# A change to a kernel

A Trainium2 kernel in Tile. Each change is traced through the code before it is run; then its result is given, and at the end why.

## The inputs

From the reference program:

~~~python
D_MODEL = 1024
BATCH = 1
SEQ = 256
DEPTH = 1
CHUNK = 64
Q_BLOCK = 128
MIX_WIDTH = D_MODEL
HG_WIDTH = MIX_WIDTH // 2
HG_HEADS = 4
HG_DK = HG_WIDTH // HG_HEADS
FOX_WIDTH = MIX_WIDTH - HG_WIDTH
FOX_HEADS = 8
FOX_DH = FOX_WIDTH // FOX_HEADS
IN_COLS = 4 * HG_WIDTH + 3 * FOX_WIDTH + FOX_HEADS
N_EXPERT_GROUPS = 4
EXPERTS_PER_GROUP = 4
N_EXPERTS = N_EXPERT_GROUPS * EXPERTS_PER_GROUP
TOP_K = 2
EXPERT_HIDDEN = D_MODEL // 2
NORM_EPS = 1e-6
NEG_INF = -1e30
DEPTH_2 = 2
RMS_EPS = 1e-6
D_FF = 2816
SSD_WIDTH = D_MODEL
SSD_HEADDIM = 64
SSD_HEADS = SSD_WIDTH // SSD_HEADDIM
SSD_GROUPS = 2
SSD_HPG = SSD_HEADS // SSD_GROUPS
SSD_STATE = 128
SSD_CONV = 5
SSD_CHUNK = 128
SSD_XBC = SSD_WIDTH + 2 * SSD_GROUPS * SSD_STATE
MLA_HEADS = 8
MLA_Q_LORA = D_MODEL // 4
MLA_KV_LORA = D_MODEL // 8
MLA_NOPE = 64
MLA_ROPE = 32
MLA_QK = MLA_NOPE + MLA_ROPE
MLA_V = 64
MLA_WIDTH = MLA_HEADS * MLA_V
ROPE_BASE = 10000.0
ATTN_BLOCK = 128
CONV_WIDTH = D_MODEL // 2
CONV_K = 3
def setup_inputs(seed=0):
    out = dict(first_inputs(seed))
    for name, value in second_inputs(seed + 1).items():
        if name != "x":
            out[name + "_2"] = value
    return out
def setup_inputs(seed=0):
    import zlib
    import numpy as np
    out = dict(_drawn_inputs(seed))
    spreads = {}
    factors = {'hg_norm': 2.831,
     'b_expert': 3.204,
     'mla_q_norm_2': 2.732,
     'mla_k_head_norm_2': 2.678,
     'b_group': 3.161}
    for name, (base, spread) in spreads.items():
        noise = np.random.default_rng([zlib.crc32(name.encode()), seed]).standard_normal(out[name].shape)
        drawn = base * np.exp(spread * noise) if base else spread * noise
        out[name] = __import__('jax').numpy.asarray(drawn.astype(out[name].dtype))
    for name, factor in factors.items():
        out[name] = (out[name] * factor).astype(out[name].dtype)
    return out
~~~

## The kernel

This version passes the check below. Parts that the changes do not touch are left out, as marked.

~~~python
import math
from contextlib import ExitStack
import numpy as np
import concourse.bacc as bacc
import concourse.bass as bass
import concourse.tile as tile
from concourse import bass_utils, mybir
F32 = mybir.dt.float32
F32R = mybir.dt.float32r
BF16 = mybir.dt.bfloat16
I32 = mybir.dt.int32
AF = mybir.ActivationFunctionType
# ... lines 13 to 15 left out
P = 128
# ... lines 17 to 20 left out
CH = 2048
# ... lines 22 to 27 left out
NMORE = 4
# ... lines 29 to 44 left out
def _colstacked(parts):
    off, outs, pos = {}, [], 0
    for name, a in parts:
        off[name] = (pos, a.shape[1])
        outs.append(a)
        pos += a.shape[1]
    return off, np.ascontiguousarray(np.concatenate(outs, axis=1))
def layout(inp):
# ... lines 53 to 66 left out
    for nm in ("ffn1", "ffn2"):
        for l in range(2):
            g, u, d = (f[f"{nm}_w_{s}_2"][l] for s in ("gate", "up", "down"))
# ... lines 70 to 72 left out
            for i in range(11):
                for j in (2 * i, 2 * i + 1):
                    ch.append(np.concatenate([gt[j], ut[j]], axis=1))
                ch.append(dn[i])
# ... lines 77 to 93 left out
    cp = [("final", _cols(f["final_norm"])), ("attn_norm", _cols(f["attn_norm"])), ("ffn_norm", _cols(f["ffn_norm"])),
# ... lines 95 to 115 left out
    rp.append(("final", f["final_norm"]))
# ... lines 117 to 120 left out
COL_SIZES = [("final", 8), ("attn_norm", 8), ("ffn_norm", 8), ("lb0", 4), ("lb1", 4), ("hg_norm", 1), ("fox_norm", 1),
# ... lines 122 to 129 left out
ROW_SIZES.append(("final", 1024))
# ... lines 131 to 138 left out
def constants():
# ... lines 140 to 150 left out
          ("inv", np.tile((10000.0 ** (-np.arange(16, dtype=np.float32) / np.float32(16))).astype(np.float32), (P, 1)))]
    c["cf"] = np.concatenate([a for _, a in fc], axis=1).astype(np.float32)
    lev = []
    for L in (1, 2, 4, 8, 16, 32, 64):
        s, t = i[:, None], i[None, :]
        lev.append(((s // (2 * L) == t // (2 * L)) & (s % (2 * L) < L) & (t % (2 * L) >= L)).astype(np.int32))
    c["lev"] = np.concatenate(lev, axis=1).astype(np.int32)
    return c
CF_OFF, CF_N = _offsets([("ident", 128), ("incl", 128), ("excl", 128), ("low", 128), ("lowi", 128),
                           ("esel", 16), ("w4", 4), ("half8", 32), ("iota", 128), ("inv", 16)])
class Weights:
    def __init__(self, sub):
        self.sub, self.hi, self.lo = sub, [], []
    def __call__(self, a, n):
        i, o = divmod(a, self.sub)
        return self.hi[i][:, o:o + n], self.lo[i][:, o:o + n]
class Kern:
    def __init__(self, tc, ctx, io):
        self.tc, self.nc, self.ctx, self.io = tc, tc.nc, ctx, io
        nc = self.nc
        ep = lambda *a, **k: ctx.enter_context(tc.tile_pool(*a, **k))
        self.const = ep(name="const", bufs=1)
        self.res = ep(name="res", bufs=1)
        self.act = ep(name="act", bufs=1)
        self.wp = ep(name="wp", bufs=1)
        self.sm = ep(name="sm", bufs=3)
        self.ps = ep(name="ps", bufs=1, space=PSUM)
        self.X = [self.res.tile([P, D], F32, name=f"X{t}") for t in range(TB)]
        self.cf = self.const.tile([P, CF_N], F32, name="cf")
        self.colt = self.const.tile([P, COL_N], F32, name="colt")
        self.rowt = self.const.tile([P, ROW_N - D], F32, name="rowt")
        with tc.high_priority(offset=100000):
# ... lines 183 to 189 stand in the diff
    def half_X(self, h):
        s = slice(h * 512, (h + 1) * 512)
        for t in range(TB):
            self.nc.sync.dma_start(self.X[t][:, s], self.io["x"][t][:, s])
    def small_inputs(self):
        nc, rows = self.nc, self.io["rows"]
        nc.sync.dma_start(self.colt[:, 24:], self.io["cols"][:, 24:])
        nc.sync.dma_start(self.cf[:, P:], self.io["cf"][:, P:])
        nc.sync.dma_start(self.rowt, bass.AP(tensor=rows.tensor, offset=rows.offset, ap=[[0, P], [1, ROW_N - D]]))
    def cfs(self, n):
        o, s = CF_OFF[n]
        return self.cf[:, o:o + s]
    def col(self, n, i=None):
        o, s = COL_OFF[n]
        return self.colt[:, o:o + s] if i is None else self.colt[:, o + i:o + i + 1]
    def row(self, n):
        o, m = ROW_OFF[n]
        return self.rowt[:, o:o + m]
    def bank(self, tag="wk", bufs=None):
        return self.ps.tile([P, 512], F32, name=tag, tag=tag, bufs=bufs or 4)
    def load(self, ap, n=CH, sub=1024, eng=None):
        nc = self.nc
        w = Weights(sub)
        with self.tc.high_priority(offset=AHEAD):
            if self.ready:
                raw = self.ready.pop(0)
            else:
                raw = self.raw()
                for a in range(0, n, sub if self.fine else n):
                    s = slice(a, a + (sub if self.fine else n))
                    nc.sync.dma_start(raw[:, s], ap[:, s])
            for a in range(0, n, sub):
                hi = self.wp.tile([P, 1024], F32R, name="hi", tag="hi", bufs=5)
                lo = self.wp.tile([P, 1024], F32R, name="lo", tag="lo", bufs=5)
                s = slice(a, a + sub)
                nc.scalar.copy(hi[:, :sub], raw[:, s])
                (eng or nc.vector).tensor_tensor(lo[:, :sub], raw[:, s], hi[:, :sub].bitcast(F32), op=OP.subtract)
# ... lines 227 to 232 stand in the diff
        nc.tensor.matmul(out, ah, bl, start=False, stop=False)
        nc.tensor.matmul(out, al, bh, start=False, stop=stop)
    def rsqrt(self, out, ss, scale, n, pool=True):
        nc = self.nc
        v = self.sm.tile([P, 32], F32, name="rsv")[:, :n]
        nc.vector.tensor_scalar(v, ss, scale, EPS, op0=OP.mult, op1=OP.add)
        if n <= 2 and pool:
            nc.gpsimd.tensor_tensor(out, v, self.nhalf[:, :n], op=OP.pow)
            return
        y = self.sm.tile([P, 32], F32, name="rsy")[:, :n]
        c = self.sm.tile([P, 32], F32, name="rsc")[:, :n]
        self.newton(out, v, y, c)
    def newton(self, out, v, y, c):
        nc = self.nc
        nc.vector.tensor_scalar(c.bitcast(I32), v.bitcast(I32), 1, None, op0=OP.logical_shift_right)
        nc.vector.tensor_scalar(y.bitcast(I32), c.bitcast(I32), -1.0, float(0x5F3759DF), op0=OP.mult, op1=OP.add)
        for i in range(3):
            nc.vector.tensor_tensor(c, y, y, op=OP.mult)
            nc.vector.scalar_tensor_tensor(c, c, -0.5, v, op0=OP.mult, op1=OP.mult)
            nc.vector.scalar_tensor_tensor(out if i == 2 else y, c, 1.5, y, op0=OP.add, op1=OP.mult)
    def urgent(self):
        return self.tc.high_priority(offset=URGENT)
    def add_to_X(self, t, n, ps, scale):
        x = self.X[t][:, n * 512:(n + 1) * 512]
        with self.urgent():
# ... lines 258 to 270 left out
    def half_parts(self, h):
        out = []
        for n in "hl":
            a = self.act.tile([P, 4, T], F32R, name=f"x{n}{h}", tag=f"x{n}{h}")
            out.append([a[:, i] for i in range(4)])
        return out
    def enter(self, h):
        gain = self.gains[0]
        if gain is None:
# ... lines 280 to 284 left out
        hi, lo = self.half_parts(h)
        xh += hi
        xl += lo
        for k, ps in self.half_T(h):
            with self.urgent():
                for j in range(2):
                    g = self.fin[:, k + j:k + j + 1] if gain == "fin" else self.col(gain, k + j)
                    s = slice(j * T, (j + 1) * T)
# ... lines 293 to 295 left out
        if h == 1:
            self.gains.pop(0)
    def inv_rms(self, pool=True):
        nc = self.nc
        ss = self.sm.tile([P, 2, TB], F32, name="ss")
        inv = self.sm.tile([P, TB], F32, name="inv")
        for n in range(2):
            for t in range(TB):
                junk = self.act.tile([P, 512], BF16, name="junk")
                nc.scalar.activation(junk, self.X[t][:, n * 512:(n + 1) * 512], AF.Square, accum_out=ss[:, n, t:t + 1])
        nc.vector.tensor_tensor(ss[:, 0], ss[:, 0], ss[:, 1], op=OP.add)
        self.rsqrt(inv, ss[:, 0], 1.0 / D, TB, pool)
        return inv
    def bcast(self, inv, pool=None):
        nc = self.nc
        ps = self.bank("acc")
        for t in range(TB):
            nc.tensor.matmul(ps[:, t * P:(t + 1) * P], inv[:, t:t + 1].to_broadcast([P, P]), self.ident,
                             start=True, stop=True)
        o = self.act.tile([P, T], F32, name="invb")
        nc.scalar.copy(o, ps[:, :T])
        return o
    def ffn(self, w, final=False):
        with self.tc.tile_pool(name="ffn", bufs=1) as fp:
            self._ffn(fp, self.io[w], final)
    def final_norm(self, fp):
        nc, rows = self.nc, self.io["rows"]
        row = fp.tile([P, D], F32, name="final")
        nc.scalar.dma_start(row, bass.AP(tensor=rows.tensor, offset=rows.offset + ROW_OFF["final"][0],
                                         ap=[[0, P], [1, D]]))
        inv = self.inv_rms()
        for t in range(TB):
            nc.vector.scalar_tensor_tensor(self.X[t], self.X[t], inv[:, t:t + 1], row, op0=OP.mult, op1=OP.mult)
        inv1 = self.inv_rms()
        nc.vector.tensor_tensor(inv, inv, inv1, op=OP.mult)
        return inv
    def _ffn(self, fp, ap, final):
        nc = self.nc
# ... lines 334 to 348 stand in the diff
                                        invb.unsqueeze(1).to_broadcast([P, 2, T]), op=OP.mult)
            else:
                nc.vector.tensor_tensor(gu[:, 0], gate[:, :T], invb, op=OP.mult)
                nc.vector.tensor_tensor(gu[:, 1], up[:, :T], invb, op=OP.mult)
            sg = fp.tile([P, T], F32, name="sg", bufs=2)
            nc.scalar.activation(sg, gu[:, 0], AF.Silu)
            h = fp.tile([P, T], F32, name="h", bufs=2)
            nc.vector.tensor_tensor(h, gu[:, 1], sg, op=OP.mult)
            hh = fp.tile([P, T], F32R, name="hh", bufs=4)
            hl = fp.tile([P, T], F32R, name="hl", bufs=4)
            nc.scalar.copy(hh, h)
            nc.vector.tensor_sub(hl, h, hh.bitcast(F32))
            return hh, hl
        def gate_up(j):
            w = self.load(ap[3 * (j // 2) + j % 2])
# ... lines 364 to 370 stand in the diff
                for t in range(TB):
                    ts = slice(t * P, (t + 1) * P)
                    if i == 10 and n == 1 and t == 1:
                        self.enter(0)
                    for j in range(2):
                        hh, hl = hs[j]
                        self.mm3(acc[t][n], hh[:, ts], hl[:, ts], *w(j * 1024 + n * 512, 512),
# ... lines 378 to 388 stand in the diff
                down(j // 2 - 1, hs[:2], acc)
                hs = hs[2:]
    def block1(self):
        self.n512 = 6
        with self.tc.tile_pool(name="blk1", bufs=1) as mp:
            self._block1(mp)
    def projA(self, w_ap, xh, xl, tag="wk", between=None):
        ps = [self.bank(tag) for _ in range(TB)]
        for c in range(2):
            w = self.load(w_ap[c])
            for k in range(4):
                kk = c * 4 + k
                for t in range(TB):
                    ts = slice(t * P, (t + 1) * P)
                    self.mm3(ps[t], xh[kk][:, ts], xl[kk][:, ts], *w(k * 512, 512), kk == 0, kk == KT - 1)
                if k % 2 and between is not None:
                    between(c * 4 + k)
        return ps
    def _block1(self, mp):
        nc, io = self.nc, self.io
        win, wout = io["win"], io["wout"]
        lev = mp.tile([P, 7 * P], I32, name="lev")
        v = mp.tile([P, TB, 512], F32, name="hv")
        self.enter(0)
        xh, xl = self.xT
# ... lines 414 to 419 left out
        self.fine = True
        ps = self.projA(win[4:6], xh, xl, "acc", between)
        self.fine = False
        with self.tc.high_priority(offset=AHEAD):
            self.small_inputs()
            nc.sync.dma_start(lev, io["lev"])
        self.setup()
        inv = self.inv_rms()
        for t in range(TB):
            nc.scalar.activation(v[:, t], ps[t], AF.Copy, scale=inv[:, t:t + 1])
        invb = self.bcast(inv)
        iv2 = invb.unsqueeze(1).to_broadcast([P, 2, T])
# ... lines 432 to 447 left out
        f = mp.tile([P, 4, T], F32, name="hf", tag="C", bufs=2)
# ... lines 449 to 453 left out
        cum = self.fox_cum(mp, xh, xl, invb)
# ... lines 455 to 478 left out
        logits, turn, values = self.fox_steps(mp, fq, fk, fv, cum, fo)
# ... lines 480 to 487 left out
        turn(0)
        def during_values(k):
            u = k // 2 + 2
            logits(u)
            turn(u - 1)
            if u % 2:
                step()
        def during_gate(k):
            if k == 1:
                turn(5)
# ... lines 498 to 504 left out
        ps = self.projA(win[12:14], xh, xl, "acc", during_values)
# ... lines 506 to 508 left out
        ps = self.projA(win[6:8], xh, xl, "acc", during_gate)
        post = []
        gates = mp.tile([P, TB, 512], F32, name="hg", tag="fq")
        for t in range(TB):
# ... lines 513 to 517 left out
            post.append(g)
        self.slots = [s for h in range(2) for s in zip(*self.half_parts(h))]
# ... lines 520 to 530 left out
        self.head_norm(mp, o, 4, P, post=post)
        acc = [[self.bank("acc") for _ in range(2)] for _ in range(TB)]
        ops = self.head_T(mp, fo, 8, 64, lambda i: self.col("fox_norm"))
        self.out_proj(acc, wout, 2, ops, True, False)
        ops = self.head_T(mp, o, 4, P, lambda i: hgn)
        def tail(n, t):
            self.add_to_X(t, n, acc[t][n], 1.0)
            self.moe_enter(n, t)
        self.out_proj(acc, wout, 0, ops, False, True, tail)
# ... lines 540 to 560 left out
    def hgrn_factors(self, mp, H, li):
# ... lines 562 to 565 left out
        C = mp.tile([P, 4, T], F32, name="C", tag="C", bufs=2)
# ... lines 567 to 574 left out
    def hgrn_scores(self, H, li, C):
        nc = self.nc
        S, SX, lev = H["S"], H["SX"], H["lev"]
        if li == 0:
# ... lines 579 to 581 left out
            nc.scalar.copy(SX.rearrange("p h q -> p (h q)"), ps)
# ... lines 583 to 592 left out
    def fox_cum(self, mp, xh, xl, invb):
# ... lines 594 to 597 left out
        nc.scalar.copy(fh, wf)
        nc.vector.tensor_sub(fl, wf, fh.bitcast(F32))
        ps = self.bank()
        for k in range(KT):
            s = slice(k * 8, (k + 1) * 8)
# ... lines 603 to 606 left out
        nc.vector.tensor_tensor(x, ps[:8, :T], invb[:8], op=OP.mult)
# ... lines 608 to 629 left out
    def fox_steps(self, mp, fq, fk, fv, cum, o):
# ... lines 631 to 637 left out
        def logits(u):
            t, n, hs = heads(u)
# ... lines 640 to 642 left out
            for j, h in enumerate(hs):
# ... lines 644 to 648 left out
            self.softmax(mp, p, ps, len(hs), 1.0)
        def turn(u):
            p = st.pop(("p", u))
            ps = self.bank()
            for i in range(4):
                s = slice(i * P, (i + 1) * P)
# ... lines 655 to 657 left out
        def values(u):
            t, n, hs = heads(u)
            pt = st.pop(("t", u))
            ps = self.bank()
            nb = t + 1
            for j, h in enumerate(hs):
# ... lines 664 to 669 left out
            self.normalise_heads(mp, pair[:, j0:j0 + len(hs), par], ps, len(hs))
        return logits, turn, values
    def more_raw(self, n):
        self.morectx = self.tc.tile_pool(name="more", bufs=1)
        self.more, self.nmore = self.morectx.__enter__(), n
    def fewer_raw(self):
        self.morectx.__exit__(None, None, None)
        self.nmore = 0
    def raw(self, more=None):
        self.turn = (self.turn + 1) % (NRAW + self.nmore)
        if more if more is not None else self.turn < self.nmore:
            return self.more.tile([P, CH], F32, name="more", tag="more", bufs=NMORE)
        return self.wp.tile([P, CH], F32, name="raw", tag="raw", bufs=NRAW)
    def prefetch(self, aps):
        out = []
        for ap in aps:
            out.append(self.raw(True))
            self.nc.sync.dma_start(out[-1], ap)
        return out
    def moe(self):
        with self.tc.tile_pool(name="moe", bufs=1) as mp:
            self._moe(mp)
    def moe_enter(self, n, t):
        nc = self.nc
        if n == 0 and t == 0:
            self.xT = self.raw().rearrange("p (k t) -> p k t", k=KT)
            self.xtok, self.rps = [], []
        if t == 0:
            self.xtok.append([self.act.tile([P, TB, 512], F32R, name=f"xt{p}{n}", tag=f"x{p}{n}") for p in "hl"])
        hi, lo = self.xtok[n]
        x = self.X[t][:, n * 512:(n + 1) * 512]
        last = n == 1 and t == 1
        def turn(n, t):
            ps = self.bank()
            for k in range(4):
                nc.tensor.transpose(ps[:, k * P:(k + 1) * P], self.X[t][:, (4 * n + k) * P:(4 * n + k + 1) * P], self.ident)
            self.evacuate(self.xT[:, 4 * n:4 * n + 4, t * P:(t + 1) * P], ps.rearrange("p (k t) -> p k t", k=4), n == t)
        def route(n, t):
            if n == 0:
                self.rps.append(self.bank())
            for k in range(4 * n, 4 * n + 4):
                nc.tensor.matmul(self.rps[t][:20, :P], self.wr[:, k], self.xT[:, k, t * P:(t + 1) * P],
                                 start=k == 0, stop=k == KT - 1)
        if n == 0 and t == 1:
            turn(0, 0)
        if n == 1 and t == 0:
            turn(0, 1)
            route(0, 0)
            route(0, 1)
        if last:
            turn(1, 0)
            route(1, 0)
            turn(1, 1)
            route(1, 1)
        with self.urgent():
            nc.scalar.copy(hi[:, t], x)
            (nc.gpsimd if last else nc.vector).tensor_tensor(lo[:, t], x, hi[:, t].bitcast(F32), op=OP.subtract)
    def _moe(self, mp):
        nc = self.nc
        with self.urgent():
# ... lines 730 to 736 stand in the diff
            self.moe_pass(mp, R, 1)
        self.ready, self.nmore = ready, NMORE
    def first_max(self, mp, name, p, also=None):
        nc = self.nc
        m = mp.tile([P, TB, 1], F32, name=name + "m")
        nc.vector.tensor_reduce(m[:, :, 0], p, axis=AX.X, op=OP.max)
        sc = mp.tile([P, TB, 4], F32, name=name + "s")
        nc.vector.tensor_tensor(sc, p, m.to_broadcast([P, TB, 4]), op=OP.is_equal)
        nc.vector.tensor_tensor(sc, sc, self.cfs("w4").unsqueeze(1).to_broadcast([P, TB, 4]), op=OP.mult)
        ms = mp.tile([P, TB, 1], F32, name=name + "k")
        nc.vector.tensor_reduce(ms[:, :, 0], sc, axis=AX.X, op=OP.max)
        oh = mp.tile([P, TB, 4], F32, name=name + "o")
        if also is not None:
            nc.vector.tensor_tensor(also, sc, ms.to_broadcast([P, TB, 4]), op=OP.is_equal)
        nc.vector.tensor_tensor(oh, sc, ms.to_broadcast([P, TB, 4]), op=OP.is_equal)
        return m, oh
    def route(self, mp, inv):
        nc = self.nc
        lt = mp.tile([20, T], F32, name="Lt")
        for t in range(TB):
            nc.vector.tensor_copy(lt[:, t * P:(t + 1) * P], self.rps[t][:20, :P])
        ps = self.bank()
        L = mp.tile([P, TB, 20], F32, name="L")
        for t in range(TB):
            nc.tensor.transpose(ps[:, 20 * t:20 * t + 20], lt[:, t * P:(t + 1) * P], self.ident[:20, :20])
# ... lines 762 to 780 left out
    def gates(self, mp, R):
# ... lines 782 to 817 left out
        nc.scalar.copy(gp[:, :, 0], gt)
        nc.vector.tensor_tensor(gp[:, :, 1], gt, gp[:, :, 0].bitcast(F32), op=OP.subtract)
        return gp
    def moe_pass(self, mp, R, p):
        nc, w = self.nc, self.io["wmoe"]
# ... lines 823 to 833 left out
        def gather(k):
            ps = self.bank()
            hi, lo = self.xtok[k // 4]
            s = slice(k % 4 * P, (k % 4 + 1) * P)
            for t in range(TB):
                r = pm[:, t].rearrange("p g s -> p (g s)")
                nc.tensor.matmul(ps, hi[:, t, s], r, start=t == 0, stop=False)
                nc.tensor.matmul(ps, lo[:, t, s], r, start=False, stop=t == 1)
# ... lines 842 to 858 left out
        def place(g, n, y):
            yh = mp.tile([P, 512], F32R, name="yh", bufs=2)
            yl = mp.tile([P, 512], F32R, name="yl", bufs=2)
            with self.urgent():
                nc.scalar.copy(yh, y)
                nc.vector.tensor_sub(yl, y, yh.bitcast(F32))
            def scatter():
                for t in range(TB):
                    ps = self.bank()
                    sl = pt[:, g, t * P:(t + 1) * P]
                    nc.tensor.matmul(ps, sl, yh, start=True, stop=False)
                    nc.tensor.matmul(ps, sl, yl, start=False, stop=True)
                    self.add_to_X(t, n, ps, 1.0)
            return scatter
        def half(i, part):
            sl = slice(i // 4 * P, (i // 4 + 1) * P)
            ps = self.bank("wk" if i or part else "acc")
            for c in range(2):
                wt = self.load(w[6 * i + 2 * part + c], eng=None if i or part else nc.gpsimd)
                for k in range(4):
                    kk = 4 * c + k
                    self.mm3(ps, xgh[:, kk, sl], xgl[:, kk, sl], *wt(k * 512, 512), kk == 0, kk == KT - 1)
                    if i == 0 and part == 0 and kk < KT - 2:
                        gather(kk + 2)
            return ps
        def hidden(i, gate, up):
            g, e = divmod(i, 4)
            sg = mp.tile([P, 512], F32, name="msg", bufs=1)
            h = mp.tile([P, 512], F32, name="mh", bufs=2)
            with self.urgent():
                nc.scalar.activation(sg, gate, AF.Silu, scale=gs[:, g, 4:5])
                nc.vector.scalar_tensor_tensor(h, up, gs[:, g, e:e + 1], sg, op0=OP.mult, op1=OP.mult)
            return h
        def hidden_T(h):
            ps = self.bank()
            for k in range(4):
                nc.tensor.transpose(ps[:, k * P:(k + 1) * P], h[:, k * P:(k + 1) * P], self.ident)
            hh = mp.tile([P, 512], F32R, name="mhh", bufs=2)
            hl = mp.tile([P, 512], F32R, name="mhl", bufs=2)
            with self.urgent():
# ... lines 899 to 905 stand in the diff
                if wt[c] is None:
                    wt[c] = self.load(w[6 * i + 4 + c])
                for k in range(2):
# ... lines 909 to 914 stand in the diff
                for j in range(2):
                    for t in range(TB):
                        nc.tensor.transpose(ps[:, j * T + t * P:j * T + (t + 1) * P], pm[:, t, g + j].bitcast(F32),
                                            self.ident)
                nc.scalar.copy(pt[:, g:g + 2].rearrange("p a t -> p (a t)"), ps)
        h, todo, acc = None, [], None
        for i in range(17):
            gate = half(i, 0) if i < 16 else None
            if i == 0 and p == 0:
                R["gp"] = self.gates(mp, R)
            if i:
                hp = hidden_T(h)
            for f in todo:
                f()
            todo = []
            if i < 16:
                up = half(i, 1)
                if i == 0:
                    slot_gates()
                h = hidden(i, gate, up)
            if i == 1:
                slots_T()
# ... lines 937 to 945 stand in the diff
        nc, c = self.nc, self.const
        self.ones = c.tile([P, 1], F32, name="ones")
        nc.vector.memset(self.ones, 1.0)
        self.esel = c.tile([P, 16], F32R, name="esel")
        nc.vector.tensor_copy(self.esel, self.cfs("esel"))
        self.epair = c.tile([48, 16, 64], F32R, name="epair")
        nc.vector.tensor_copy(self.epair, self.cfs("esel")[:48].unsqueeze(2).to_broadcast([48, 16, 64]))
        self.identb = c.tile([P, P], BF16, name="identb")
        nc.vector.tensor_copy(self.identb, self.ident)
        self.onesb = c.tile([P, P], BF16, name="onesb")
        nc.vector.memset(self.onesb, 1.0)
        self.exclb = c.tile([P, P], BF16, name="exclb")
        nc.vector.tensor_copy(self.exclb, self.cfs("excl"))
        self.fin = c.tile([P, KT], F32, name="fin")
        nc.vector.tensor_tensor(self.fin, self.col("final"), self.col("ffn1_norm0"), op=OP.mult)
        self.wr = c.tile([P, KT, 20], F32, name="wr")
        nc.vector.tensor_tensor(self.wr, self.col("wr").rearrange("p (k e) -> p k e", k=KT),
                                self.col("ffn_norm").unsqueeze(2).to_broadcast([P, KT, 20]), op=OP.mult)
        self.maskb = []
        for nm in ("low", "excl"):
            m = c.tile([P, P], BF16, name=f"mask_{nm}")
            nc.vector.tensor_scalar(m, self.cfs(nm), NEG, None, op0=OP.mult)
            self.maskb.append(m)
        self.rows48 = []
        for i in range(5):
            z = c.tile([P, T], F32R, name=f"rows{i}")
            nc.vector.tensor_scalar(z, self.ones.to_broadcast([P, T]), 0.0, None, op0=OP.mult)
            self.rows48.append(z)
# ... lines 974 to 979 left out
    def rope_tables(self):
        nc, c = self.nc, self.const
        posi = c.tile([P, TB], I32, name="posi")
        nc.scalar.dma_start(posi, self.io["pos"])
# ... lines 984 to 988 left out
            nc.vector.tensor_scalar(ang[:, 1, t], self.cfs("inv"), posf[:, t:t + 1], None, op0=OP.mult)
# ... lines 990 to 1009 left out
    def projB2(self, ap, xh, xl, tag="acc", between=None):
        w = self.load(ap)
        ps = self.bank(tag)
        for j in range(2):
            self.projB(ps[:, j * T:(j + 1) * T], w, j * 1024, xh, xl)
            if between is not None:
                between()
        return ps
    def t256(self, mp, name):
        return mp.tile([P, T], F32, name=name, tag="t256", bufs=6)
    def t512(self, mp, name):
        return mp.tile([P, 512], F32, name=name, tag="t512", bufs=self.n512)
    def mix(self, l):
        self.n512 = 6
        with self.tc.tile_pool(name=f"mix{l}", bufs=1) as mp:
            self._mix(l, mp)
    def _mix(self, l, mp):
        nc, io = self.nc, self.io
        win, wlat, wout = io[f"win2_{l}"], io[f"wlat_{l}"], io[f"wout2_{l}"]
        xh, xl = self.xT
        lat = mp.tile([P, TB, 448], F32, name="lat", tag="lat")
        lps = [self.bank("acc") for _ in range(TB)]
        for c in range(2):
            w = self.load(wlat[c], 4 * 448, 896)
            for k in range(4):
                for t in range(TB):
                    ts = slice(t * P, (t + 1) * P)
# ... lines 1037 to 1040 left out
        inv = self.inv_rms()
        for t in range(TB):
            nc.scalar.activation(lat[:, t], lps[t][:, :448], AF.Copy, scale=inv[:, t:t + 1])
        invb = self.bcast(inv)
        iv2 = invb.unsqueeze(1).to_broadcast([P, 2, T])
        invb2 = mp.tile([P, T], F32, name="invb2")
        nc.scalar.activation(invb2, invb, AF.Square)
# ... lines 1048 to 1061 left out
        cv = dict(y=mp.tile([P, 4, T], F32, name="cvy"), pp=pp, at={}, invb2=invb2, invb=invb, ops=[])
        todo, fill = [], []
        def proj(c):
            ps = self.projB2(win[c], xh, xl, between=lambda: fill.pop(0)() if fill else None)
            while todo:
                todo.pop(0)()
            return ps
        def X(c):
            todo.extend(self.conv5(mp, c, proj(c), xs, cwh, cbh, xp[c % 2], iv2))
        def V(c):
            self.conv3(l, mp, c, proj(6 + c), cv)
        def Z(c):
# ... lines 1074 to 1080 left out
            todo.append(silu)
# ... lines 1082 to 1093 left out
        fill.append(lambda: None)
# ... lines 1095 to 1103 left out
        for i in range(4):
            cv["ops"].append(self.conv_tile(l, mp, cv, i))
        Z(3)
        while fill:
            fill.pop(0)()
        while todo:
            todo.pop(0)()
# ... lines 1111 to 1130 left out
    def conv3(self, l, mp, c, ps, cv):
# ... lines 1132 to 1134 left out
        nc.scalar.copy(sb, ps)
# ... lines 1136 to 1142 left out
                nc.vector.tensor_tensor(pp[:, 1:T + 1], o, cv["at"][i], op=OP.mult)
# ... lines 1144 to 1152 left out
                nc.vector.tensor_tensor(y, o, cv["at"][i], op=OP.mult)
    def conv_rms(self, mp, cv):
        nc = self.nc
        sel = self.cfs("half8").rearrange("p (i a) -> p i a", i=4)
        ps = self.bank()
# ... lines 1158 to 1169 left out
        nc.vector.tensor_tensor(r, r, cv["invb"][:8], op=OP.mult)
        nc.scalar.copy(z[:8], r)
        nc.vector.tensor_tensor(z[32:40], r, z[:8].bitcast(F32), op=OP.subtract)
        cv["row"] = z
    def conv_tile(self, l, mp, cv, i):
# ... lines 1175 to 1181 left out
        hh, hl = self.ring_parts(mp)
        nc.scalar.copy(hh, yn)
        nc.vector.tensor_sub(hl, yn, hh.bitcast(F32))
        return hh, hl
    def parts(self, mp):
        return self.slots.pop(0) if self.slots else self.ring_parts(mp)
    def ring_parts(self, mp):
        return (mp.tile([P, T], F32R, name="oh", tag="oh", bufs=4), mp.tile([P, T], F32R, name="ol", tag="ol", bufs=4))
    def out_tile(self, acc, wt, i, hh, hl, first, last, tail=None):
        for h in range(2):
            for t in range(TB):
                ts = slice(t * P, (t + 1) * P)
                self.mm3(acc[t][h], hh[:, ts], hl[:, ts], *wt(i * 1024 + h * 512, 512), first, last)
                if tail is not None:
                    tail(h, t)
    def out_proj(self, acc, w, c0, ops, first, last, tail=None):
        n = len(ops)
        for j in range(0, n, 2):
            wt = self.load(w[c0 + j // 2])
            if tail is not None and j == n - 2:
                for h in range(2):
                    for t in range(TB):
                        for i in range(2):
                            hh, hl = (a[:, t * P:(t + 1) * P] for a in ops[j + i])
                            self.mm3(acc[t][h], hh, hl, *wt(i * 1024 + h * 512, 512), False, i == 1)
                        tail(h, t)
                return
            for i in range(2):
                self.out_tile(acc, wt, i, *ops[j + i], first and j + i == 0, last and j + i == n - 1)
    def ssd_prepare(self, l, mp, lat):
# ... lines 1212 to 1214 left out
        raw, ab, dt, ld, nd = mk("dtraw"), mk("dtab"), mk("dt"), mk("dtln"), mk("dtna")
        nc.vector.tensor_tensor(raw, lat[:, :, 416:448], dtb.unsqueeze(1).to_broadcast([P, TB, 32]), op=OP.add)
        nc.scalar.activation(ab, raw, AF.Abs)
# ... lines 1218 to 1221 left out
        nc.vector.scalar_tensor_tensor(dt, raw, 0.0, ab, op0=OP.max, op1=OP.add)
# ... lines 1223 to 1226 left out
        for d in range(2):
            rp = self.bank()
            tri = self.cfs(("incl", "lowi")[d])
            hd = slice(16 * d, 16 * d + 16)
# ... lines 1231 to 1235 left out
            tgt.append(self.split_rows(d, 16, rp[:16, :T], -1.0))
            src.append(self.split_rows(2 + d, 16, rp[:16, T:]))
        up = self.bank()
        nc.tensor.matmul(up[:, 0:16], self.cfs("low"), nd[:, 0, 0:16], start=True, stop=True)
        nc.tensor.matmul(up[:, 16:32], self.cfs("excl"), nd[:, 1, 16:32], start=True, stop=True)
        u = mp.tile([P, 32], F32, name="u")
        for d in range(2):
            hd = slice(16 * d, 16 * d + 16)
            nc.vector.scalar_tensor_tensor(u[:, hd], up[:, hd], -1.0, ld[:, d, hd], op0=OP.mult, op1=OP.add)
        nc.scalar.activation(u, u, AF.Exp)
        tx = self.rows48[4]
        for t in range(TB):
            nc.scalar.copy(tx[:48, t * P:(t + 1) * P], tgt[1 - t][:48, t * P:(t + 1) * P])
        return dict(tgt=tgt, src=src, u=u, tx=tx)
    def ssd_operands(self, mp, S, xs):
# ... lines 1251 to 1255 left out
        for g in range(2):
# ... lines 1257 to 1260 left out
            for t in range(TB):
                nc.scalar.copy(cb[:, g, 0, t], ps[:, t * T + t * P:t * T + t * P + P])
                nc.scalar.copy(cb[:, g, 1, t], ps[:, t * T + (1 - t) * P:t * T + (1 - t) * P + P])
            for t in range(TB):
# ... lines 1265 to 1267 left out
                nc.scalar.copy(xt[:, t, 8 * g:8 * g + 8].rearrange("p h q -> p (h q)"), ps)
# ... lines 1269 to 1272 left out
    def ssd_scan(self, l, mp, S, xs, zs, wout, mla, cv):
        nc = self.nc
        xt, xu, cb = S["xt"], S["xu"], S["cb"]
        inv = mp.tile([P, 2, TB], F32, name="ginv")
        ssq = mp.tile([P, 2, T], F32, name="ssq", tag="v65")
        slots = [s for h in range(2) for s in zip(*self.half_parts(h))]
        def decay(i):
            ms = []
            for d in range(2):
# ... lines 1282 to 1290 left out
                for t in range(TB):
                    ts = slice(t * P, (t + 1) * P)
# ... lines 1293 to 1295 left out
                ms.append(m)
# ... lines 1297 to 1302 left out
        def outputs(i, mv):
# ... lines 1304 to 1310 left out
            for d in range(2):
                s = slice(T + (1 - d) * P, T + (2 - d) * P)
                nc.tensor.matmul(yp[:, s], xu[:, d, 2 * i:2 * i + 2].rearrange("p a q -> p (a q)"),
                                 cb[:, g, 1, d], start=True, stop=True)
            for j in range(2):
                for t in range(TB):
                    ts = slice(t * P, (t + 1) * P)
# ... lines 1318 to 1324 left out
            hh, hl = slots[i]
            gn = self.col(f"ssd_norm{l}", i)
            nc.scalar.activation(hh, y, AF.Copy, scale=gn)
            nc.vector.scalar_tensor_tensor(hl, y, gn, hh.bitcast(F32), op0=OP.mult, op1=OP.subtract)
# ... lines 1329 to 1334 left out
            return hh, hl
        def project(i, hh, hl):
            g = i // 4
            if i % 4 == 0:
                S["acc"] = [[self.bank("acc") for _ in range(2)] for _ in range(TB)]
            if i % 2 == 0:
                S["wt"] = self.load(wout[2 + i // 2], eng=nc.gpsimd)
            if i % 4 < 3:
                self.out_tile(S["acc"], S["wt"], i % 2, hh, hl, i % 4 == 0, False)
# ... lines 1344 to 1348 left out
            self.out_tile(S["acc"], S["wt"], 1, hh, hl, False, True,
                          lambda n, t: self.add_to_X(t, n, S["acc"][t][n], inv[:, g, t:t + 1]))
        def project_others(c, ops, n, tag):
            wt = self.load(wout[c + n], eng=nc.gpsimd)
            for t in range(TB):
# ... lines 1354 to 1356 left out
                for i in range(4):
                    hh, hl = (a[:, t * P:(t + 1) * P] for a in ops[i])
                    self.mm3(ps, hh, hl, *wt(i * 512, 512), i == 0, i == 3)
                self.add_to_X(t, n, ps, 1.0)
        mv, ops = {}, {}
        for i in range(10):
            if i < 8:
                mv[i] = decay(i)
            if i < 2:
                project_others(0, cv["ops"], i, "acc")
            if i == 1:
                self.head_norm(mp, mla["o"], 8, 64)
            if 0 <= i - 1 < 8:
                ops[i - 1] = outputs(i - 1, mv.pop(i - 1))
# ... lines 1371 to 1374 left out
            if i >= 2:
                project(i - 2, *ops.pop(i - 2))
# ... lines 1377 to 1389 left out
        inv = mp.tile([P, 2, TB], F32, name="linv")
# ... lines 1391 to 1401 left out
    def mla_project(self, l, mp, M):
        nc, io = self.nc, self.io
# ... lines 1404 to 1406 left out
        for k in range(3):
# ... lines 1408 to 1411 left out
            hh, hl = self.parts(mp)
            nc.scalar.activation(hh, ps[:, :T], AF.Copy, scale=g)
            nc.vector.scalar_tensor_tensor(hl, ps[:, :T], g, hh.bitcast(F32), op0=OP.mult, op1=OP.subtract)
            lt.append((hh, hl))
# ... lines 1416 to 1418 left out
        hs = mp.tile([P, 2, 16], F32, name="hss")
        w = self.load(io[f"wuq_{l}"], 1536, 768)
        for t in range(TB):
            ts = slice(t * P, (t + 1) * P)
            for n in range(2):
# ... lines 1424 to 1430 left out
                nc.vector.tensor_reduce(hs[:, 0, 8 * t + 4 * n:8 * t + 4 * n + 4], sq, axis=AX.X, op=OP.add)
        w = self.load(io[f"wukv_{l}"], 1024)
        for t in range(TB):
            ts = slice(t * P, (t + 1) * P)
            for n in range(2):
# ... lines 1436 to 1440 left out
                nc.scalar.copy(self.v65(v, t)[:, 4 * n:4 * n + 4, 0:64], pv[:, :, 64:128])
                nc.vector.tensor_tensor(k[:, t, 4 * n:4 * n + 4, 0:64], pv[:, :, 0:64],
                                        kh[:, 0:64].unsqueeze(1).to_broadcast([P, 4, 64]), op=OP.mult)
                nc.vector.tensor_reduce(hs[:, 1, 8 * t + 4 * n:8 * t + 4 * n + 4], sq, axis=AX.X, op=OP.add)
# ... lines 1445 to 1448 left out
        M.update(q=q, k=k, v=v, hs=hs, kp=kp)
    def mla_heads(self, l, mp, M):
        nc = self.nc
        q, k, hs, kp, ss = M["q"], M["k"], M["hs"], M["kp"], M["ss"]
        inv = mp.tile([P, 2, 16], F32, name="hinv")
        nc.vector.tensor_tensor(hs[:, 1].rearrange("p (t h) -> p t h", t=TB), hs[:, 1].rearrange("p (t h) -> p t h", t=TB),
                                ss[:, 2].unsqueeze(2).to_broadcast([P, TB, 8]), op=OP.add)
        self.rsqrt(inv.rearrange("p a h -> p (a h)"), hs.rearrange("p a h -> p (a h)"), 1.0 / 96, 32)
# ... lines 1457 to 1463 left out
    def mla_steps(self, mp, M):
# ... lines 1465 to 1488 left out
        def turn(u):
            ps = self.bank()
            for i in range(4):
                s = slice(i * P, (i + 1) * P)
# ... lines 1493 to 1495 left out
        def values(u):
            t, h = u // 4, u % 4 * 2
            pt = st.pop(u)
# ... lines 1499 to 1505 left out
        def step(i):
            for f, u in ((values, i - 4), (turn, i - 2), (logits, i)):
# ... lines 1508 to 1511 left out
    def evacuate(self, out, ps, vector):
        with self.urgent():
            if vector:
                self.nc.vector.tensor_copy(out, ps)
            else:
                self.nc.scalar.copy(out, ps)
    def softmax(self, mp, p, ps, n, scale):
        nc = self.nc
        mx = mp.tile([P, 4], F32, name="mx", tag="mx", bufs=3)[:, :n]
# ... lines 1521 to 1523 left out
        for j in range(n):
            s = slice(j * w, (j + 1) * w)
            nc.scalar.activation(p[:, s], ps[:, s], AF.Exp, scale=scale, bias=mx[:, j:j + 1])
    def normalise_heads(self, mp, o, ps, n):
        nc = self.nc
        pv = ps[:, :n * 96].rearrange("p (h d) -> p h d", h=n)
        rs = mp.tile([P, 4, 1], F32, name="rs", bufs=2)[:, :n]
        nc.vector.reciprocal(rs, pv[:, :, 64:65])
        nc.vector.tensor_tensor(o, pv[:, :, 0:64], rs.to_broadcast([P, n, 64]), op=OP.mult)
    def head_norm(self, mp, o, nh, dh, ts=(0, 1), post=None):
# ... lines 1534 to 1536 left out
        ss = mp.tile([P, 16], F32, name="oss", bufs=2)[:, :n]
        inv = mp.tile([P, 16], F32, name="oinv", bufs=2)[:, :n]
# ... lines 1539 to 1543 left out
        for i, t in enumerate(ts):
            nc.vector.tensor_tensor(o[:, t], o[:, t], inv[:, i * nh:(i + 1) * nh].unsqueeze(2).to_broadcast([P, nh, dh]),
                                    op=OP.mult)
            if post is not None:
                of = o[:, t].rearrange("p h d -> p (h d)")
                nc.vector.tensor_tensor(of, of, post[t], op=OP.mult)
    def head_T(self, mp, o, nh, dh, gain):
# ... lines 1551 to 1553 left out
        for i in range(w // P):
# ... lines 1555 to 1558 left out
            hh, hl = self.parts(mp)
            g = gain(i)
            nc.scalar.activation(hh, ps[:, :T], AF.Copy, scale=g)
            nc.vector.scalar_tensor_tensor(hl, ps[:, :T], g, hh.bitcast(F32), op0=OP.mult, op1=OP.subtract)
            ops.append((hh, hl))
        return ops
    def plan(self, phases):
        self.gains = []
        for ph in phases:
            if ph[0] == "block1":
                self.gains.append("attn_norm")
            elif ph[0] == "mix":
                self.gains.append(f"mix_norm{ph[1]}")
            elif ph[0] == "ffn":
                self.gains.append("fin" if len(ph) > 2 else f"{ph[1][:4]}_norm{ph[1][5]}")
        self.gains.append(None)
    def store(self, out):
        for n in range(2):
            for t in range(TB):
                s = slice(n * 512, (n + 1) * 512)
                self.nc.sync.dma_start(out[t * P:(t + 1) * P, s], self.X[t][:, s])
def body(tc, io, out, phases):
    with ExitStack() as ctx:
        k = Kern(tc, ctx, io)
# ... lines 1583 to 1586 left out
PHASES = [("more_raw", NMORE), ("block1",), ("moe",), ("ffn", "ffn1_0", True), ("fewer_raw",),
          ("rope_tables",), ("mix", 0), ("ffn", "ffn2_0"), ("ffn", "ffn1_1"), ("mix", 1), ("ffn", "ffn2_1")]
def build(arrs, phases=PHASES):
    nc = bacc.Bacc("TRN2", target_bir_lowering=False, num_devices=1)
    io = {n: nc.dram_tensor(f"in_{n}_dram", a.shape, mybir.dt.from_np(a.dtype), kind="ExternalInput").ap()
          for n, a in arrs.items()}
    out = nc.dram_tensor("out_0_dram", (T, D), F32, kind="ExternalOutput").ap()
    with tile.TileContext(nc) as tc:
        body(tc, io, out, phases)
# ... lines 1596 to 1601 left out
~~~

## The check

Each version is built for the chip and then run in the instruction-level simulator with its race detector on. The run must end, and the outputs must be finite and agree with the reference within bounds. A version can fail by a data race, a semaphore race, a deadlock, NaN or inf, wrong values, a read of memory that it has not written, or a refusal by the build. The simulator fills memory that was never written with NaN and refuses most reads of bytes that still belong to an earlier tile. Tile gives a tile its slot at its first write; tiles of one tag take their slots in the order in which the code first writes them, while other ready work may be reordered; a deadlock over slots is found when the kernel is built.

## Change 1, to the kernel above

~~~diff
--- before.py
+++ after.py
@@ -183,7 +183,7 @@
             self.half_X(0)
             nc.scalar.dma_start(self.cf[:, :P], io["cf"][:, :P])
             nc.scalar.dma_start(self.colt[:, :24], io["cols"][:, :24])
-        self.turn, self.nmore, self.ready, self.slots, self.fine = 0, 0, [], [], False
+        self.turn, self.nmore, self.ready, self.slots, self.fine, self.first = 0, 0, [], [], False, None
         self.ident = self.cfs("ident")
         self.nhalf = self.const.tile([P, 2], F32, name="nhalf")
         nc.gpsimd.memset(self.nhalf, -0.5)
@@ -227,6 +227,18 @@
                 w.hi.append(hi)
                 w.lo.append(lo)
         return w
+    def load_apart(self, ap):
+        nc = self.nc
+        w = Weights(CH)
+        raw = self.raw(False)
+        hi, lo = (self.more.tile([P, CH], F32R, name=f"more{i}", tag="more", bufs=NMORE) for i in range(2))
+        nc.sync.dma_start(raw, ap)
+        for a in range(0, CH, 1024):
+            s = slice(a, a + 1024)
+            nc.scalar.copy(hi[:, s], raw[:, s])
+            nc.vector.tensor_sub(lo[:, s], raw[:, s], hi[:, s].bitcast(F32))
+        w.hi, w.lo = [hi], [lo]
+        return w
     def mm3(self, out, ah, al, bh, bl, start, stop):
         nc = self.nc
         nc.tensor.matmul(out, ah, bh, start=start, stop=False)
@@ -334,15 +346,15 @@
         if final:
             self.enter(0)
         xh, xl = self.xT
-        w = self.load(ap[0])
+        w, self.first = self.first or self.load(ap[0]), None
         first = [self.bank("acc") for _ in range(2)]
         for part in range(2):
             self.projB(first[part][:, :T], w, part * 1024, xh, xl, 0, 4)
         self.enter(1)
         for part in range(2):
             self.projB(first[part][:, :T], w, part * 1024, xh, xl, 4, 8)
-        invb = self.bcast(self.final_norm(fp) if final else self.inv_rms())
-        def hidden(gate, up):
+        inv = self.final_norm(fp) if final else self.inv_rms()
+        def hidden(gate, up=None):
             gu = fp.tile([P, 2, T], F32, name="gu", bufs=2)
             if up is None:
                 nc.vector.tensor_tensor(gu, gate.rearrange("p (a t) -> p a t", a=2),
@@ -364,7 +376,7 @@
             ps = self.bank()
             for part in range(2):
                 self.projB(ps[:, part * T:(part + 1) * T], w, part * 1024, xh, xl)
-            return hidden(ps, None)
+            return ps
         def down(i, hs, acc):
             w = self.load(ap[3 * i + 2])
             for n in range(2):
@@ -378,11 +390,13 @@
                                  i == 0 and j == 0, i == 10 and j == 1)
                     if i == 10:
                         self.add_to_X(t, n, acc[t][n], 0.5)
-        hs = [hidden(*first)]
+        ps = gate_up(1)
+        invb = self.bcast(inv)
+        hs = [hidden(*first), hidden(ps)]
         acc = None
-        for j in range(1, 23):
+        for j in range(2, 23):
             if j < 22:
-                hs.append(gate_up(j))
+                hs.append(hidden(gate_up(j)))
             if j % 2 == 0:
                 if acc is None:
                     acc = [[self.bank("acc") for _ in range(2)] for _ in range(TB)]
@@ -730,7 +744,9 @@
             inv = self.inv_rms(False)
             R = self.route(mp, inv)
         self.moe_pass(mp, R, 0)
-        ready = self.prefetch([self.io["ffn1_0"][i] for i in (0, 1, 3, 2)])
+        ap = self.io["ffn1_0"]
+        self.first = self.load_apart(ap[0])
+        ready = self.prefetch([ap[i] for i in (1, 3)])
         n = nc.values_load(R["big"][0:1, 0:1], min_val=0, max_val=T)
         self.nmore = 0
         with self.tc.If(n > P):
@@ -899,7 +915,7 @@
                 nc.scalar.copy(hh, ps)
                 nc.vector.tensor_sub(hl, ps, hh.bitcast(F32))
             return hh, hl
-        def down(i, hh, hl, acc):
+        def down(i, hh, hl, acc, after=None):
             e = i % 4
             wt = [None, None]
             for n, c in ((0, 0), (0, 1), (1, 0), (1, 1)) if i == 15 else ((0, 0), (1, 0), (0, 1), (1, 1)):
@@ -909,6 +925,8 @@
                     ks = slice((2 * c + k) * P, (2 * c + k + 1) * P)
                     self.mm3(acc[n], hh[:, ks], hl[:, ks], *wt[c](k * 1024 + n * 512, 512),
                              e == 0 and c == 0 and k == 0, e == 3 and c == 1 and k == 1)
+                if after is not None and (n, c) == (0, 1):
+                    after()
         def slots_T():
             for g in range(0, 4, 2):
                 ps = self.bank()
@@ -937,9 +955,13 @@
             if i:
                 if i % 4 == 1:
                     acc = [self.bank("acc") for _ in range(2)]
-                down(i - 1, *hp, acc)
-                if i % 4 == 0:
-                    todo = [place((i - 1) // 4, n, acc[n]) for n in range(2)]
+                if i < 16:
+                    down(i - 1, *hp, acc)
+                    if i % 4 == 0:
+                        todo = [place(i // 4 - 1, n, acc[n]) for n in range(2)]
+                else:
+                    down(15, *hp, acc, lambda: todo.append(place(3, 0, acc[0])))
+                    todo.append(place(3, 1, acc[1]))
         for f in todo:
             f()
     def setup(self):
~~~

### Trace

**Step 1. The hunks.**
1. `__init__`: adds `self.first = None`.
2. `load_apart`: one `raw` tile [128, 2048] F32 (tag "raw"); `hi`, `lo` [128, 2048] F32R in pool `more`, tag "more", `bufs=NMORE` = 4.
3. `_ffn`: `w` comes from `self.first` if set; `bcast` is split off from `inv`; `up` defaults to None.
4. `gate_up` returns its "wk" bank instead of calling `hidden`.
5. `gate_up(1)`, then `bcast(inv)` (tag "acc"), then two `hidden` calls; the loop starts at j = 2.
6. `_moe`: `load_apart(ap[0])` and a prefetch of chunks 1 and 3, both before `tc.If`.
7. `down` of `moe_pass` gains `after`, called at `(n, c) == (0, 1)`.
8. At i = 16, `place(3, 0, ...)` runs through `after`, and `place(3, 1, ...)` after `down`.

**Step 2. Does each `load` still receive the right prefetched chunk?**
`load` does `raw = self.ready.pop(0)` and ignores `ap` while `ready` is non-empty, so only order counts.
- Old order: `ap[0]`; `gate_up(1)` reads `3*0+1` = 1; `gate_up(2)` reads `3*1+0` = 3; `down(0)` reads 2. That is the list (0, 1, 3, 2).
- New order: chunk 0 from `self.first`; `gate_up(1)` pops chunk 1; j = 2 runs `gate_up(2)` and pops chunk 3; `down(0)` finds `ready` empty and loads `ap[2]` by its own DMA.

`self.ready` is assigned only after the `If` (`self.ready, self.nmore = ready, NMORE`), so `moe_pass(mp, R, 1)` pops nothing. The lists match.

**Step 3. Are `self.first` and its view right?**
`Weights(CH)` has `sub` = 2048. A call `w(1024 + o, n)` gives `divmod` = (0, 1024 + o), the same columns as piece 1, offset o, under `sub` = 1024. The body of `projB` is left out. The loop `a` = 0, 1024 writes `hi[:, 0:2048]` and `lo[:, 0:2048]` fully, from `raw`, which `dma_start(raw, ap)` fills. `Weights` defines neither `__len__` nor `__bool__`, so `self.first or ...` picks it. The tuple assignment resets it to None, so later FFN phases call `self.load(ap[0])`.

**Step 4. Are the new operands legal?**
`nc.scalar.copy` into F32R SBUF and a vector subtract into F32R SBUF with `hi.bitcast(F32)` as input are compute-engine writes with 4-byte elements. The DMA is F32 to F32 on `nc.sync`, so it does not cast; the Trainium skill, "DMA: Bandwidth & Descriptors", says a float32r destination always casts and needs GpSimd, and here no DMA targets `hi` or `lo`. Both subtract inputs start at partition 0. All four "more" tiles are 2048 × 4 = 8192 bytes per partition, so the pool stays at 4 × 8 KiB.

**Step 5. Do the "more" slots suffice across the `If`?**
Live across the block: `hi`, `lo`, chunk 1, chunk 3, which is 4 tiles for 4 slots. Inside the block `self.nmore = 0`, so `raw()` computes `self.turn < 0`, false, and takes tag "raw" only. Earlier "more" tiles come from `load` and are released once split. `self.xT` in `moe_enter` may be one; its readers `route(1, 1)` finish before `_moe`. After the block, `hi` and `lo` are freed by the last `projB(..., 4, 8)`, whose inputs do not come from a "more" slot that is still to be granted. No cycle forms on this tag.

**Step 6. Does `raw(False)` behave?**
The condition reads `more if more is not None else ...`, which is False, so the tile has tag "raw". Its only readers are the two copies and two subtracts written before the `If`. The slot is therefore free for pass 1. `self.turn` advances three times instead of four, which only shifts the choice of pool for later loads.

**Step 7. Do the PSUM tags hold in the reordered `_ffn`?**
Tag "acc", 4 slots, in order of first write: `first[0]`, `first[1]`, the `bcast` bank, then four `acc` banks at j = 2. This order is unchanged; 3 are live until `hidden(*first)` releases two and `nc.scalar.copy(o, ps[:, :T])` the third.
Tag "wk", 4 slots: the bank of `gate_up(1)` is now held until `hidden(ps)`, which needs `invb`. The chain to `invb` is `inv_rms`, `rsqrt`, `bcast`, and it uses only an "acc" bank. The `enter(1)` banks come earlier in code order; `half_T` is left out.
On TensorE the `bcast` matmuls now follow the `gate_up(1)` matmuls, which depend on `xh`, `xl` and `load`, none of which needs `invb`. That leaves no wait in a circle.

**Step 8. Does `final_norm` still see the right X?**
`inv = self.final_norm(fp)` stays after `enter(1)`, so its in-place write of `self.X[t]` follows the reads in `enter`. Nothing in `gate_up(1)` reads X or rewrites `inv`; `load` allocates nothing in `self.sm`. `hidden` is a closure over `invb`, which is bound before the first call.

**Step 9. The loop by hand.**
Start: `hs` = [h0, h1].
- j = 2: append h2; `down(0, [h0, h1])`; `hs` = [h2].
- j = 3: append h3. j = 4: append h4; `down(1, [h2, h3])`.
- j = 12: `down(5, [h10, h11])`.
- j = 22: no append; `down(10, [h20, h21])`.

At most 3 pairs are live against `bufs=4` for `hh`, `hl`. `gu` has `bufs=2`, and each is released inside its own `hidden`. Indices agree with the old loop.

**Step 10. Is `acc[0]` complete when `after` fires?**
For i = 15 the order is (0,0), (0,1), (1,0), (1,1). At (0,1), e = 3, c = 1, k = 1 gives `stop` on `acc[0]`; its group opened at i = 12 (`e == 0 and c == 0 and k == 0`). `after()` sits after the k loop, so `place` copies a finished sum. `acc[1]` is a separate tile in its own bank; the Trainium skill, "PSUM — Partial Sum Buffer", reports that different banks run clean together. The copy and subtract on the same bank are tracked tile accesses, the second reading `yh` from the first.

**Step 11. `place` indices and `todo`.**
i = 4, 8, 12: `i // 4 - 1` = 0, 1, 2, equal to `(i - 1) // 4`. At i = 16, `todo = []` is set earlier in the trip, then receives the scatters for n = 0 and n = 1; the final `for f in todo` runs both. `yh`, `yl` have `bufs=2` and two are live; group 2's pair was released by the scatters at i = 13, long before.

**Step 12. Weighing.**
Chunk order, slot counts, bank use and loop indices all close on printed lines. The riskiest new access is `hi`/`lo` in tag "more", held over the `If` with all 4 slots taken; `self.nmore = 0` before `tc.If(n > P)` closes it. The residual risk is a build objection to F32 and F32R tiles under one tag, on which the Trainium skill does not say anything. The version is expected to pass.

Verdict before the run: it passes the check (chance of passing: 85 in 100).

### Result

The version passed the check.

## Why change 1 passed

A near version deadlocked:

~~~text
DeadlockException: Deadlock detected!
Tile hi_4349 (needed by I-4322, BassTileConditionalBlock from kernel.py::741) is waiting for a slot of tag 'hi' (without tag= or offset=, a tile's tag is its name) of pool 'wp' (bufs=5); only 2 of that tag's slots are held (by hi_4300, hi_4304), but this control-flow block can't start until as many are free as its body uses.
Tile more_7249 (needed by I-7250, InstDMACopy from kernel.py::220) is waiting for a slot of tag 'more' (without tag= or offset=, a tile's tag is its name) of pool 'more' (bufs=4); all of that tag's slots are held by more_4294, more_4296, more_4298, more_7180.
[cut]
~~~

From that version to this one:

~~~diff
--- before.py
+++ after.py
@@ -228,4 +228,16 @@
                 w.lo.append(lo)
         return w
+    def load_apart(self, ap):
+        nc = self.nc
+        w = Weights(CH)
+        raw = self.raw(False)
+        hi, lo = (self.more.tile([P, CH], F32R, name=f"more{i}", tag="more", bufs=NMORE) for i in range(2))
+        nc.sync.dma_start(raw, ap)
+        for a in range(0, CH, 1024):
+            s = slice(a, a + 1024)
+            nc.scalar.copy(hi[:, s], raw[:, s])
+            nc.vector.tensor_sub(lo[:, s], raw[:, s], hi[:, s].bitcast(F32))
+        w.hi, w.lo = [hi], [lo]
+        return w
     def mm3(self, out, ah, al, bh, bl, start, stop):
         nc = self.nc
@@ -734,7 +746,6 @@
         self.moe_pass(mp, R, 0)
         ap = self.io["ffn1_0"]
-        ready = self.prefetch([ap[i] for i in (0, 1, 3, 2)])
-        self.ready = [ready.pop(0)]
-        self.first = self.load(ap[0])
+        self.first = self.load_apart(ap[0])
+        ready = self.prefetch([ap[i] for i in (1, 3)])
         n = nc.values_load(R["big"][0:1, 0:1], min_val=0, max_val=T)
         self.nmore = 0
~~~

The change prepares the first FFN weights before `tc.If(n > P)`, so they stay live across the block until `_ffn` reads them. The risk is which tag holds them.

The message states the rule: a control-flow block cannot start until as many slots of a tag are free as its body uses. The near version wrote `self.first = self.load(ap[0])`. `load` splits `CH` = 2048 in steps of `sub` = 1024, giving two "hi" and two "lo" tiles of `wp` (`bufs=5`); the message shows two held, `hi_4300` and `hi_4304`. Their readers are the `projB` calls of `_ffn`, after the block. `moe_pass(mp, R, 1)` inside the block calls `load` repeatedly and needed more than the 3 slots left, so I-4322 never started. The wait of `more_7249` likely follows from that. The build gave no program.

In the passing version `hi, lo = (self.more.tile([P, CH], F32R, ... tag="more", bufs=NMORE) ...)` moves them to a tag that the body does not allocate, because `self.nmore = 0` sends `raw()` to tag "raw". The prefetch shrinks to `(1, 3)`: 2 + 2 = 4 tiles for `NMORE` = 4. The "raw" tile of `load_apart` has all its readers before the block. Behaviour on a chip: not run.

The trace in hindsight. Step 5 decided it: four "more" tiles live over the block for four slots, and `self.nmore = 0` keeps the body off that tag. Step 6 cleared tag "raw". No step counted "hi" and "lo" of `wp` at the block's entry; the printed part of the message names "hi" as the tag on which the near version's block waited.

Step 6's "three times instead of four" holds before the block: four `raw(True)` calls in `prefetch` become one `raw(False)` and two `raw(True)`. After the block, `down(0)` finds `ready` empty and adds one `raw()` call.

Steps 3 and 7 rested on the left-out `projB` and `half_T`; step 5's "released once split" on pass 0 lines partly left out. The result settles step 12's doubt: the build accepts F32 and F32R tiles under one tag.

To carry over. When a tile written before a `tc.If` block is read only after it, list the tags that the block's body allocates and check that the held tiles leave as many slots of each tag free as the body uses.
